# A change to a kernel

A Trainium2 kernel in raw Bass. Each change is traced through the code before it is run; then its result is given, and at the end why.

## The inputs

From the reference program:

~~~python
D_MODEL = 2048
BATCH = 1
SEQ = 256
DEPTH = 1
CHUNK = 64
HEAD_DIM = 64
T5_HEADS = 16
A_HEADS = T5_HEADS
A_KV_HEADS = 2
A_WINDOW_CHUNKS = 2
A_WIDTH = A_HEADS * HEAD_DIM
B_HEADS = T5_HEADS
B_WIDTH = B_HEADS * HEAD_DIM
B_LATENT = 256
IDX_HEADS = 8
IDX_DIM = 64
TOPK_MAX = 256
B_QBLOCK = 128
C_HEADS = 16
C_WIDTH = C_HEADS * HEAD_DIM
C_PREV_CHUNKS = 8
C_REL_MAX = 256
C_REL_SIZE = CHUNK + C_REL_MAX
T5_PAST_BUCKETS = 24
T5_FUT_BUCKETS = 8
T5_BUCKETS = T5_PAST_BUCKETS + T5_FUT_BUCKETS
T5_PAST_EXACT = 12
T5_FUT_EXACT = 4
T5_MAX_DIST = 128
RMS_EPS = 1e-6
NEG = -1e30
PROJ_SIZES = (
    A_WIDTH, A_KV_HEADS * HEAD_DIM, A_KV_HEADS * HEAD_DIM, A_WIDTH,
    B_WIDTH, B_LATENT, IDX_HEADS * IDX_DIM, IDX_DIM, IDX_HEADS, B_WIDTH,
    C_WIDTH, C_WIDTH, C_WIDTH, C_WIDTH,
    D_MODEL, D_MODEL, D_MODEL,
)
PROJ_COLS = sum(PROJ_SIZES)
kernel_name = "hybrid_chunk_causal_swa_dsa_chunkattn"
_drawn_inputs = setup_inputs
def setup_inputs(seed: int = 0) -> dict:
    key = jax.random.key(seed)
    ks = jax.random.split(key, 14)
    f32 = jnp.float32
    nrm = lambda k, shape, scale: jax.random.normal(k, shape, f32) * scale
    return {
        "x": nrm(ks[0], (BATCH, SEQ, D_MODEL), 1.0),
        "ln_g": 1.0 + nrm(ks[1], (DEPTH, D_MODEL), 0.02),
        "w_in": nrm(ks[2], (DEPTH, D_MODEL, PROJ_COLS), D_MODEL ** -0.5),
        "ckv_g": 1.0 + nrm(ks[3], (DEPTH, B_LATENT), 0.02),
        "w_uk": nrm(ks[4], (DEPTH, B_HEADS, HEAD_DIM, B_LATENT), B_LATENT ** -0.5),
        "w_uv": nrm(ks[5], (DEPTH, B_HEADS, B_LATENT, HEAD_DIM), B_LATENT ** -0.5),
        "sink": nrm(ks[6], (DEPTH, A_HEADS), 0.5),
        "c_rel_bias": nrm(ks[7], (DEPTH, C_HEADS, C_REL_SIZE), 0.2),
        "t5_bias": nrm(ks[8], (T5_HEADS, T5_BUCKETS), 0.2),
        "w_pa": nrm(ks[9], (DEPTH, A_WIDTH, D_MODEL), A_WIDTH ** -0.5),
        "w_pb": nrm(ks[10], (DEPTH, B_WIDTH, D_MODEL), B_WIDTH ** -0.5),
        "w_pc": nrm(ks[11], (DEPTH, C_WIDTH, D_MODEL), C_WIDTH ** -0.5),
        "w_o": nrm(ks[12], (DEPTH, D_MODEL, D_MODEL), D_MODEL ** -0.5),
        "final_g": 1.0 + nrm(ks[13], (D_MODEL,), 0.02),
    }
def setup_inputs(seed=0):
    import zlib
    import numpy as np
    out = dict(_drawn_inputs(seed))
    spreads = {}
    factors = {'ln_g': 5.729,
     'ckv_g': 8.0,
     'sink': 8.0,
     'c_rel_bias': 6.318,
     't5_bias': 4.189,
     'final_g': 2.779}
    for name, (base, spread) in spreads.items():
        noise = np.random.default_rng([zlib.crc32(name.encode()), seed]).standard_normal(out[name].shape)
        drawn = base * np.exp(spread * noise) if base else spread * noise
        out[name] = __import__('jax').numpy.asarray(drawn.astype(out[name].dtype))
    for name, factor in factors.items():
        out[name] = (out[name] * factor).astype(out[name].dtype)
    return out
~~~

## The kernel

This version passes the check below. Parts that the changes do not touch are left out, as marked.

~~~python
import math
from contextlib import ExitStack
import numpy as np
import concourse.bass as bass
from concourse import mybir
from concourse.alu_op_type import AluOpType as ALU
F32 = mybir.dt.float32
F32R = mybir.dt.float32r
ACT = mybir.ActivationFunctionType
P = 128
SEQ, D = 256, 2048
NT = SEQ // P
KT = D // P
HD = 64
BW = 1024
LAT = 256
IH = 8
CH = 512
EPS, NEG = 1e-6, -1e30
TAKEN = -3e38
SROW = 3 * P
NPAIR = 24
SIZES = dict(qa=1024, ka=128, va=128, za=1024, qb=1024, ckv=256, iq=512, ik=64, iw=8, zb=1024,
# ... lines 24 to 34 stand in the diff
        if k == "S":
            pieces += [(part, summed) for part in ("11 22", "21 12", "U1 U3", "U2 U4")]
            summed += 1
        else:
            pieces.append((("p 11 22", "p 21 12")[plain % 2], n + plain // 2))
            plain += 1
    return pieces
BANK = (0, 6, 2, 3, 5, 4, 1, 7)
# ... lines 43 to 46 left out
CHUNKS = ([("kvc", 0, 0), ("v", 0, 0), ("v", 0, 1), ("iq", 0, 0), ("ka", 0, 0)] + quarters("q", 0)
# ... lines 48 to 50 left out
          + branch(0) + branch(1) + branch(2) + [("o", 0, 0), ("G", 3, 0), ("o", 0, 3)])
KINDS = [k for k, _, _ in CHUNKS]
PIECES = [{"uk": 1, "uv": 1, "kvc": 8, "iq": 8, "v": 8, "g": 8, "o": 8}.get(k, 4) if k != "G" else len(group_pieces(b, u)) for k, b, u in CHUNKS]
FIRST = np.cumsum([0] + PIECES).tolist()
NPIECE = FIRST[-1]
AT = {key: c for c, key in enumerate(CHUNKS)}
END = {key: FIRST[c + 1] for key, c in AT.items()}
PART = {FIRST[c] + j: (c, j, part, i) for c, k in enumerate(KINDS) if k == "G" for j, (part, i) in enumerate(group_pieces(*CHUNKS[c][1:]))}
USES = {c: [(j, n) for j, (part, _) in enumerate(group_pieces(*CHUNKS[c][1:])) for n, _ in PRODUCTS[part]]
        for c, k in enumerate(KINDS) if k == "G"}
LAST_SUM = {c: max(j for j, n in USES[c] if n == 0) for c in USES}
# ... lines 62 to 69 left out
KW = 456
# ... lines 71 to 120 left out
def base(c):
    if KINDS[c] == "o":
        return 2
    return 2 * ((c - sums_of(c)) % 2)
# ... lines 125 to 134 left out
def hybrid_trunk(nc, x, x_t, w_s, bias, ckv_g, sink, final_g, out):
    x_v = x[0].rearrange("(t p) n -> p t n", p=P)
    out_v = out[0].rearrange("(t p) n -> p t n", p=P)
    with ExitStack() as ctx:
        def sb(name, shape, dt=F32):
            return ctx.enter_context(nc.sbuf_tensor(name, shape, dt))
        def sem(name):
            return ctx.enter_context(nc.semaphore(name))
# ... lines 143 to 145 left out
        hT = sb("hT", [P, KT, 2, SEQ], F32R)
# ... lines 147 to 171 left out
        ssq_o = sb("ssq_o", [P, NT, 5])
        ssq_f = sb("ssq_f", [P, NT])
        mean_f = sb("mean_f", [P, NT])
        mean_h = sb("mean_h", [P, NT])
        mean_sq = sb("mean_sq", [P, 3, NT])
# ... lines 177 to 202 left out
        h_hi, h_lo = hT[:, :, 0, :], hT[:, :, 1, :]
# ... lines 204 to 215 left out
        out_rows = blocks[:, 4 * BW:6 * BW], rows[:, 0:2 * BW]
        merged_v = merged[:, :].rearrange("p (t n) -> p t n", t=NT)
# ... lines 218 to 233 left out
        def x_cols(kt, n=1):
            return big[:, 16 + SEQ * kt:16 + SEQ * (kt + n)]
        pair = [ctx.enter_context(nc.psum_tensor(f"bank{n}", [P, 2, CH], F32)) for n in range(4)]
        bank = [pair[n // 2][:, n % 2, :] for n in range(8)]
# ... lines 238 to 252 left out
        used = sem("used")
# ... lines 254 to 261 left out
        h_summed = sem("h_summed")
# ... lines 263 to 285 left out
        mean_ready = sem("mean_ready")
# ... lines 287 to 317 left out
        mT_hi = sem("mT_hi")
        mT_lo = sem("mT_lo")
        sq_ready = sem("sq_ready")
        sum_ready = sem("sum_ready")
        gained = sem("gained")
        x_added = sem("x_added")
# ... lines 324 to 329 stand in the diff
            return [w[:, g % RING, 0:width(g)] for w in (w_hi, w_lo)]
        def source(g):
            if g in RAW_OF:
                return raw[:, RAW_OF[g] % RAWS, 0:width(g)]
            n = PART[g][2] == "U2 U4"
            return usum[:, SUMS.index(g - n) % 2, int(n), :]
# ... lines 336 to 343 left out
        def half_of_sums(k, again):
            return slice(2, NS_OUT if again else NS) if k else slice(0, 2)
# ... lines 346 to 361 left out
        def band_cols(p, half):
            cols = slice(HD * (p // 4), HD * (p // 4 + 1))
# ... lines 364 to 384 left out
        def _(sp):
# ... lines 386 to 403 left out
            for j in range(8):
# ... lines 405 to 407 left out
                if j < 2:
                    sp.dma_start(raw[:, j, 0:KW], w_s[j, :, 0:KW]).then_inc(raw_half[j], 16)
                    sp.dma_start(raw[:, j, KW:2 * KW], w_s[j, :, KW:2 * KW]).then_inc(raw_in[j], 16)
# ... lines 411 to 414 left out
            for g in range(8, NPIECE):
# ... lines 416 to 420 left out
                if g == FIRST[AT["P", 2, 1]]:
                    sp.wait_ge(yT_lo, 6)
                    sp.dma_start(x_res, x_v).then_inc(res_in, 16)
                    sp.wait_ge(used, END["P", 1, 3])
                    sp.dma_start(fin_g, final_g.rearrange("(a n) -> a n", a=1).to_broadcast([P, D])
                                 ).then_inc(fing_in, 16)
            for t in range(NT):
                for u, scaled, by_scalar in ((2, 1, 1), (0, 2, 1), (1, 2, 2), (3, 3, 2)):
                    cols = slice(CH * u, CH * (u + 1))
                    if t == 0 or u != 1:
                        sp.wait_ge(normed, 3 * t + scaled)
                        sp.wait_ge(by_act, 2 * t + by_scalar)
                        sp.dma_start(out_v[:, t, cols], x_res[:, t, cols]).then_inc(stored, 16)
            sp.wait_ge(stored, 16 * 8)
        @block.gpsimd
        def _(pool):
            def rms(n, src, width, count):
                pool.wait_ge(ssq_ready, count)
                nc.gpsimd.tensor_scalar(mean_sq[:, n, :], src, 1.0 / width, EPS, ALU.mult, ALU.add
                                        ).then_inc(mean_ready, 1)
                pool.wait_ge(mean_ready, n + 1)
# ... lines 442 to 449 left out
            nc.gpsimd.affine_select(out=ident[:, :], in_=ident[:, :], compare_op=ALU.not_equal, fill=1.0,
                                    base=0, pattern=[[-1, P]], channel_multiplier=1).then_inc(ident_ready, 1)
# ... lines 452 to 455 left out
            for p in range(NPAIR):
                if 8 <= p < 16:
# ... lines 458 to 460 left out
                    for h in range(2):
                        pool.dma_start(b[:, h, :], chosen[:, :], accum_op=ALU.add).then_inc(bm_ready, 16)
                    pool.wait_ge(bm_ready, 32 * (p - 7))
            for t in range(NT):
                pool.wait_ge(mean_ready, 3 + t)
# ... lines 466 to 468 left out
        def _(sc):
            def hi(g):
# ... lines 471 to 473 left out
                wait(sc, used, g - RING + 1)
                nc.scalar.activation(halves(g)[0], source(g), ACT.Copy).then_inc(hi_ready, 1)
            def attend(g):
# ... lines 477 to 492 left out
                for e in range(2):
                    p = scored_at(g - 2 - e) + e
                    if 0 <= p < NPAIR:
                        sc.wait_ge(top_ready, p + 1)
                        for h in (2 * e, 2 * e + 1):
                            for t in (1, 0):
                                s = scores[:, h, s_of(p, t)]
                                nc.scalar.activation(s, s, ACT.Exp, bias=neg_top[:, h, t:t + 1],
                                                     accum_out=expsum[:, h, t:t + 1]).then_inc(exp_ready, 1)
# ... lines 502 to 509 left out
            def hT_group(k):
                for kt in range(4 * k, 4 * k + 4):
                    sc.wait_ge(x_scaled, kt + 1)
                    nc.scalar.activation(h_hi[:, kt, :], x_cols(kt), ACT.Copy).then_inc(hT_hi, 1)
            def scaled(dst, src):
                return nc.scalar.activation(dst, src, ACT.Copy, scale=rstd[:, 0, 0:1])
            def carry(c, n, scale=1.0):
                sc.wait_ge(used, FIRST[c + 1])
                nc.scalar.activation(gate[:, n % 2, SEQ:CH] if KINDS[c] != "iq" else gate[:, n // 2, SEQ * (n % 2):SEQ * (n % 2 + 1)],
                                     bank[base(c) + n][:, SEQ:CH], ACT.Copy, scale=scale).then_inc(carried, 1)
            def yT_split(b, k):
# ... lines 521 to 523 left out
                else:
                    sc.wait_ge(s_lo_ready, 2)
                    wait(sc, used, b and END["P", 0, 3])
                nc.scalar.activation(y_split[b][0][:, 4 * k:4 * k + 4, :], qT[b][:, 4 * k:4 * k + 4, :], ACT.Copy
                                     ).then_inc(yT_hi, 1)
            def copy_chunk(c):
                kind, b, u = CHUNKS[c]
                src = bank[base(c)][:, :]
                sc.wait_ge(used, FIRST[c + 1])
# ... lines 533 to 537 left out
            def tanh_chunk(c):
                sc.wait_ge(used, FIRST[c + 1])
                sc.wait_ge(dve_evac, dves_before(c))
                for t in range(NT):
# ... lines 542 to 546 left out
                    nc.scalar.activation(dst, src, ACT.Tanh, scale=0.5).then_inc(tanh_ready, 1)
            def sums_hi(k, again=0):
                n = half_of_sums(k, again)
                sc.wait_ge(h_summed, 6 + 6 * again)
                if again:
                    sc.wait_ge(used, END["G", 2, 1])
# ... lines 553 to 555 left out
            def copy_sums(c):
                sc.wait_ge(used, FIRST[c] + LAST_SUM[c] + 1)
# ... lines 558 to 561 left out
            def tanh_sums(c, parts):
                for a in parts:
                    sc.wait_ge(g_final, NT * sums_of(c) + a // 2 + 1)
                    nc.scalar.activation(gx[:, a, :], gx[:, a, :], ACT.Tanh, scale=0.5).then_inc(tanh_ready, 1)
# ... lines 566 to 573 left out
            for g in range(2):
# ... lines 575 to 578 left out
                nc.scalar.activation(w_hi[:, g, 0:KW], raw[:, g, 0:KW], ACT.Copy).then_inc(hi_half, 1)
                sc.wait_ge(raw_in[g], 16)
                nc.scalar.activation(w_hi[:, g, KW:2 * KW], raw[:, g, KW:2 * KW], ACT.Copy).then_inc(hi_ready, 1)
            for c, (kind, b, u) in enumerate(CHUNKS):
                for j in range(PIECES[c]):
# ... lines 584 to 591 left out
                    if (kind, u) == ("v", 0) and 2 <= j < 6:
                        t, cols = j // 2 - 1, slice(D // 2 * (j % 2), D // 2 * (j % 2 + 1))
                        sc.wait_ge(x_in[t], 16)
                        nc.scalar.activation(x_rows[:, t, cols], x_rows[:, t, cols], ACT.Square,
                                             accum_out=ssq_x[:, t, j % 2:j % 2 + 1]).then_inc(sq_x, 1)
                    if (kind, u) == ("v", 0) and j == 7:
                        sc.wait_ge(used, END["kvc", 0, 0])
# ... lines 599 to 603 left out
                        scaled(ckv[:, 0, :], bank[0][:, 200:KW]).then_inc(act_evac, 1)
# ... lines 605 to 609 left out
                    if (kind, u) == ("v", 1) and j == 6:
                        sc.wait_ge(act_evac, 1)
                        sc.wait_ge(dve_evac, 1)
                        for t in range(NT):
                            nc.scalar.activation(gate[:, t, 0:LAT], ckv[:, t, :], ACT.Square,
                                                 accum_out=ssq_c[:, t:t + 1]).then_inc(ssq_ready, 1)
                    if kind == "iq" and j == 3:
                        sc.wait_ge(ckvT_ready, 1)
                        sc.wait_ge(used, END["v", 0, 1])
# ... lines 619 to 621 left out
                    if kind == "q" and b == 0:
                        n = 4 * u + j
                        if n in IDX_PAIR:
                            for h in (2 * IDX_PAIR[n], 2 * IDX_PAIR[n] + 1):
                                sc.wait_ge(idx_mm, h + 1)
                                wait(sc, idx_acc, 2 * (h - 1))
                                nc.scalar.activation(scores[:, h % 2, :], bank[4 + h % 4][:, 0:SROW], ACT.Relu,
                                                     scale=HD ** -0.5).then_inc(idx_relu, 1)
# ... lines 630 to 645 left out
                    if g == OUT_SUMS + 3:
                        for t in range(NT):
                            sc.wait_ge(sum_ready, t + 1)
                            nc.scalar.activation(merged_v[:, t, 0:CH], out_rows[t][:, 0:CH], ACT.Square,
                                                 accum_out=ssq_o[:, t, 0:1]).then_inc(sq_ready, 1)
                    if c == LAST_O and j in (3, 6):
                        t = j // 6
                        sc.wait_ge(sum_ready, 2 * t + 4)
                        nc.scalar.activation(merged_v[:, t, middle], out_rows[t][:, middle], ACT.Square,
                                              accum_out=ssq_o[:, t, 1:2]).then_inc(sq_ready, 1)
                if kind in ("v", "uv"):
                    copy_chunk(c)
                if kind in SUMMED + ("iq", "z"):
                    sc.wait_ge(dve_evac, dves_before(c))
                    for n in range(BLOCKS[kind]):
                        carry(c, n, HD ** -0.5 if kind == "q" else 1.0)
# ... lines 662 to 672 stand in the diff
                    nc.scalar.activation(x_res[:, t, cols], x_res[:, t, cols], ACT.Copy, scale=rstd[:, 2, t:t + 1]
                                         ).then_inc(by_act, 1)
            sc.wait_ge(by_act, 4)
            sc.dma_start(out_v[:, 1, CH:2 * CH], x_res[:, 1, CH:2 * CH]).then_inc(stored, 16)
        @block.vector
        def _(ve):
            def lo(g):
                if g >= NPIECE:
# ... lines 681 to 684 left out
            def attend(g):
# ... lines 686 to 693 left out
                for e in range(2):
                    p = scored_at(g - 1 - e) + e
                    if 0 <= p < NPAIR:
# ... lines 697 to 705 left out
                        for h in (2 * e, 2 * e + 1):
                            for t in (1, 0):
                                nc.vector.tensor_tensor_reduce(
                                    out=scores[:, h, s_of(p, t)], in0=bank[4 + h][:, s_of(p, t)],
                                    in1=bias_t[:, e, h % 2, s_of(p, t)], scale=1.0, scalar=-3.4e38, op0=ALU.add,
                                    op1=ALU.max, accum_out=top[:, h, t:t + 1]).then_inc(biased, 1)
# ... lines 712 to 737 left out
            def uT_group(j):
                for kt in (2 * j, 2 * j + 1):
                    ve.wait_ge(uT_hi, kt - 1)
                    nc.vector.scalar_tensor_tensor(
                        u_lo[:, kt, :], x_cols(kt), ln_gT[:, kt:kt + 1],
                        u_hi[:, kt, :].bitcast(F32), ALU.mult, ALU.subtract).then_inc(uT_lo, 1)
            def uT_first(e):
                ve.wait_ge(x0_in[e], 16)
                nc.vector.tensor_scalar(u_hi[:, e, :], x_cols(e), ln_gT[:, e:e + 1], None, ALU.mult).then_inc(uT_hi0, 1)
                ve.wait_ge(uT_hi0, e + 1)
                nc.vector.scalar_tensor_tensor(u_lo[:, e, :], x_cols(e), ln_gT[:, e:e + 1],
                                               u_hi[:, e, :].bitcast(F32), ALU.mult, ALU.subtract).then_inc(uT_lo, 1)
            def x_scale(k):
                for kt in range(4 * k, 4 * k + 4):
                    nc.vector.scalar_tensor_tensor(x_cols(kt), x_cols(kt), ln_gT[:, kt:kt + 1], rstd_row[:, :],
                                                   ALU.mult, ALU.mult).then_inc(x_scaled, 1)
            def hT_group(j):
                ve.wait_ge(used, FIRST[AT["v", 0, 1]] + j + 1)
                for kt in (2 * j, 2 * j + 1):
                    ve.wait_ge(hT_hi, kt + 1)
# ... lines 758 to 791 left out
            def copy_chunk(c):
                kind, b, u = CHUNKS[c]
                src = bank[base(c) + 1][:, :]
                ve.wait_ge(used, FIRST[c + 1])
# ... lines 796 to 801 left out
            def silu_chunk(c):
                for half in range(2):
                    ve.wait_ge(carried, sums_before(c) + half + 1)
                    nc.vector.tensor_tensor(gate[:, half, SEQ:CH], bank[base(c) + half][:, 0:SEQ],
                                            gate[:, half, SEQ:CH], ALU.add).then_inc(z_sum, 1)
                if KINDS[c + 1] == "z":
                    silu_product(c)
            def silu_product(c):
                _, b, u = CHUNKS[c]
                for half in range(2):
                    ve.wait_ge(tanh_ready, tanhs_before(c) + half + 1)
# ... lines 813 to 821 left out
            def merge_chunk(c):
                _, b, n = CHUNKS[c]
                late = KINDS[c + 1] == "G"
                ve.wait_ge(used, FIRST[c + 1])
                ve.wait_ge(tanh_ready, tanhs_before(c))
                half = gate_of(c)
                dst = merged_v[:, :, CH * n:CH * (n + 1)]
                acc = pair[base(c) // 2][:, :, :]
# ... lines 830 to 838 left out
            def add_late(c):
                _, b, n = CHUNKS[c]
                if b > 0:
                    half = gate_of(c)
                    ve.wait_ge(dve_evac, dves_before(c + 1))
                    dst = merged_v[:, :, CH * n:CH * (n + 1)]
                    nc.vector.tensor_tensor(dst, dst, half, ALU.add)
            def sum_13(g):
# ... lines 847 to 851 left out
                elif SUMS.index(g) == 1:
                    ve.wait_ge(pv_ready, NPAIR // 2)
                nc.vector.tensor_tensor(two(source(g)), two(source(g - 2)),
                                        other.unsqueeze(1).to_broadcast([P, 2, CH]), ALU.add).then_inc(u_first, 1)
            def sum_24(g):
                n = SUMS.index(g)
                u1, u24 = source(g)[:, 0:CH], source(g + 1)
                wait_source(ve, g - 2)
                wait_source(ve, g - 1)
                wait_source(ve, g)
                nc.vector.tensor_tensor(u24[:, 0:CH], u1, source(g - 2)[:, CH:2 * CH], ALU.add).then_inc(u_sum, 1)
                ve.wait_ge(u_sum, 2 * n + 1)
                nc.vector.tensor_tensor(u24[:, CH:2 * CH], u24[:, 0:CH], source(g - 1), ALU.add).then_inc(u_sum, 1)
            def h_add(k, again=0):
                ve.wait_ge(used, END["P", 2, 3] if again else END["uv", 0, 1])
                if again:
                    ve.wait_ge(mT_lo, 6)
                m = NS_OUT if again else NS
                n = slice(8 * k, 8 * k + m)
                nc.vector.tensor_tensor(h_sum[:, 0:m, k, :, :].rearrange("p n t s -> p n (t s)"),
                                        h_hi[:, n, :].bitcast(F32), h_lo[:, n, :].bitcast(F32), ALU.add
                                        ).then_inc(h_summed, 1)
            def h_combine(n, again=0):
                a11, a12, a21, a22 = (h_sum[:, 0:NS_OUT if again else NS, k, t, :] for t in range(2) for k in range(2))
                ve.wait_ge(h_summed, 6 * again + n + 2)
                if n == 0:
                    ins = nc.vector.tensor_tensor(a22, a21, a22, ALU.subtract)
                elif n == 1:
                    ins = nc.vector.tensor_tensor(a21, a11, a21, ALU.subtract)
                elif n == 2:
                    ins = nc.vector.tensor_tensor(a11, a22, a11, ALU.subtract)
                else:
                    ins = nc.vector.tensor_tensor(a12, a12, a11, ALU.add)
# ... lines 885 to 890 left out
            def combine(c, n):
                done = 4 * sums_of(c)
                s = sums_in(c)
                if n == 0:
                    ve.wait_ge(g_copied, 2 * sums_of(c) + 2)
                    nc.vector.tensor_tensor(s[2], s[0], bank[BANK[0]][:, :], ALU.add).then_inc(g_comb, 1)
                    ve.wait_ge(g_comb, done + 1)
                    nc.vector.tensor_tensor(s[1], s[1], s[2], ALU.subtract).then_inc(g_comb, 1)
                else:
# ... lines 900 to 902 left out
                    nc.vector.tensor_tensor(s[2], s[2], product, ALU.add).then_inc(g_comb, 1)
            def finish_sums(c):
                ve.wait_ge(used, FIRST[c + 1])
                ve.wait_ge(g_comb, 4 * sums_of(c) + 4)
                for t in range(NT):
                    rows_t = gx[:, 2 * t:2 * t + 2, :]
                    nc.vector.tensor_tensor(rows_t, rows_t, pair[2 + t][:, :, :], ALU.add).then_inc(g_final, 1)
            def transpose_lo(n):
                ve.wait_ge(mT_hi, n + 1)
                nc.vector.tensor_tensor(h_lo[:, 2 * n:2 * n + 2, :], two(bank[4 + n % 4][:, :]),
                                        h_hi[:, 2 * n:2 * n + 2, :].bitcast(F32), ALU.subtract).then_inc(mT_lo, 1)
            def add_x(t):
                ve.wait_ge(g_comb, 4 * sums_of(LAST_O))
                nc.vector.tensor_tensor(out_rows[t][:, middle], out_rows[t][:, middle], x_res[:, t, middle], ALU.add
                                        ).then_inc(x_added, 1)
            def finish_out(t):
                ve.wait_ge(used, FIRST[LAST_O])
                ve.wait_ge(x_added, t + 1)
                sums = out_rows[t][:, middle].rearrange("p (n s) -> p n s", n=2)
                nc.vector.tensor_tensor(sums, sums, pair[2 + t][:, :, :], ALU.add).then_inc(sum_ready, 2)
            def gain_out(t):
                ve.wait_ge(sum_ready, 2 * t + 4)
                nc.vector.tensor_tensor(x_res[:, t, middle], out_rows[t][:, middle], fin_g[:, middle], ALU.mult
                                        ).then_inc(gained, 1)
            def residual():
                c = AT["o", 0, 0]
                ve.wait_ge(used, FIRST[c + 1])
                ve.wait_ge(res_in, 16)
                for t in range(NT):
                    nc.vector.tensor_tensor(out_rows[t][:, 0:CH], bank[base(c) + t][:, :], x_res[:, t, 0:CH], ALU.add
                                            ).then_inc(sum_ready, 1)
            def gain_first():
                ve.wait_ge(fing_in, 16)
                for t in range(NT):
                    ve.wait_ge(sum_ready, t + 1)
# ... lines 938 to 941 left out
            for g in range(2):
# ... lines 943 to 948 left out
                nc.vector.tensor_tensor(w_lo[:, g, KW:2 * KW], raw[:, g, KW:2 * KW],
                                        w_hi[:, g, KW:2 * KW].bitcast(F32), ALU.subtract).then_inc(lo_ready, 1)
                if g == 0:
                    uT_group(1)
            for c, (kind, b, u) in enumerate(CHUNKS):
                for j in range(PIECES[c]):
# ... lines 955 to 972 left out
                    if (kind, u) == ("v", 0) and j == 7:
                        ve.wait_ge(used, END["kvc", 0, 0])
# ... lines 975 to 987 left out
                    if (kind, u) == ("v", 1) and j == 0:
                        ve.wait_ge(row_copied, 1)
                        ve.wait_ge(uT_lo, KT)
                        ve.wait_ge(uT_hi, KT - 2)
# ... lines 992 to 997 left out
                    if kind == "iq" and j == 1:
                        ve.wait_ge(rstd_ready, 2)
                        ve.wait_ge(ckvg_in, 16)
                        for t in range(NT):
                            nc.vector.scalar_tensor_tensor(ckv[:, t, :], ckv[:, t, :], rstd[:, 1, t:t + 1], ckvg,
                                                           ALU.mult, ALU.mult).then_inc(ckv_normed, 1)
# ... lines 1004 to 1007 left out
                    if kind == "q" and b == 0:
                        n = 4 * u + j
                        if n in IDX_PAIR:
                            for h in (2 * IDX_PAIR[n], 2 * IDX_PAIR[n] + 1):
# ... lines 1012 to 1015 left out
                                for t in (1, 0):
                                    w, cols = iw[:, t, h:h + 1], t_of(t)
                                    if h == 0:
                                        ins = nc.vector.tensor_scalar(work[:, cols], scores[:, 0, cols], w, None,
                                                                      ALU.mult)
                                    else:
                                        ins = nc.vector.scalar_tensor_tensor(work[:, cols], scores[:, h % 2, cols], w,
                                                                             work[:, cols], ALU.mult, ALU.add)
                                    ins.then_inc(idx_acc, 1)
                        if n == 9:
                            ve.wait_ge(idx_acc, 2 * IH)
                            ve.wait_ge(mask_ready, 2)
                            nc.vector.scalar_tensor_tensor(work[:, :], work[:, :], IH ** -0.5, causal[:, :],
# ... lines 1029 to 1041 stand in the diff
                    if g == OUT + 4:
                        h_add(1, 1)
                        for n in range(4):
                            h_combine(n, 1)
                    if g - OUT in (5, 6):
                        sums_lo(g - OUT - 5, 1)
                    if (kind, b, u) in rounds and j == 3:
                        select_round(rounds[kind, b, u])
                    if (kind, b, u) == ("k", 0, 0) and j == 1:
                        ve.wait_ge(round_done, 16)
                        nc.vector.tensor_scalar(chosen[:, :], work[:, :], TAKEN / 2, NEG, ALU.is_ge, ALU.mult
# ... lines 1053 to 1063 left out
                    if kind == "G" and j == 0 and KINDS[c - 1] == "P":
# ... lines 1065 to 1085 left out
                if kind == "ka":
# ... lines 1087 to 1091 left out
                    for group in range(2):
                        src = slice(HD * group, HD * (group + 1))
                        for dst in (slice(0, HD), slice(HD, P)):
                            ins = nc.vector.tensor_tensor(kT_a[dst, group, :], bank[0][src, 0:SEQ],
                                                          gate[src, 0, SEQ:CH], ALU.add)
# ... lines 1097 to 1103 left out
                if kind == "G" and b < 3:
                    finish_sums(c)
                if kind == "P" and KINDS[c + 1] != "G":
                    merge_chunk(c)
            c = AT["o", 0, 3]
            cols = slice(CH * 3, CH * 4)
            for t in range(NT):
                ve.wait_ge(sq_ready, 3 + t)
                nc.vector.tensor_tensor(ssq_f[:, t:t + 1], ssq_o[:, t, 0:1], ssq_o[:, t, 1:2], ALU.add
                                        ).then_inc(part_sum, 1)
# ... lines 1114 to 1135 stand in the diff
                for part in (slice(1024, 1280), slice(0, 512)):
                    nc.vector.tensor_scalar(x_res[:, t, part], x_res[:, t, part], r, None, ALU.mult
                                            ).then_inc(normed, 1)
                nc.vector.scalar_tensor_tensor(x_res[:, t, cols], out_rows[t][:, cols], r, fin_g[:, cols],
                                               ALU.mult, ALU.mult).then_inc(normed, 1)
                if t == 0:
                    gain_out(1)
        @block.tensor
        def _(pe):
            mm = nc.tensor.matmul
            def transpose(dst, src, n=P):
                return nc.tensor.transpose(dst, src, ident[0:n, 0:n])
            def after_uk(c):
                return KINDS[c - 1] == "uk" and CHUNKS[c - 2][:2] == ("q", 1)
            def banks_free(c):
                kind = KINDS[c - 2] if c >= 2 else None
# ... lines 1152 to 1160 left out
                if kind == "o":
                    pe.wait_ge(sum_ready, NT * (CHUNKS[c - 2][2] + 1))
                if KINDS[c] == "G":
                    pe.wait_ge(o_ready, 2 * NPAIR)
                if KINDS[c - 1] == "G":
                    pe.wait_ge(g_copied, 2 * sums_of(c))
                if kind == "G":
# ... lines 1168 to 1182 stand in the diff
                w = parts(g, KW)[w_part][:, e, :]
                for t in range(NT):
                    ins = mm(bank[t][:, 0:KW], x_part[:, kt, t * P:(t + 1) * P], w,
                             start=kt == 0 and w_part == 0 and x_part is u_hi, stop=kt == KT - 1 and w_part == 1)
                return ins
            def wide_run(g, c, j, n_kt, hl_t, last):
                n_blk = BLOCKS[KINDS[c]]
                wh, _ = parts(g, n_blk * P)
                by_block = j == 0 and after_uk(c)
                steps = [(e, n) for e in range(n_kt) for n in range(n_blk)]
                if by_block:
                    steps.sort(key=lambda step: step[1])
                for e, n in steps:
                    if by_block and (e, n) == (0, 1):
                        pe.wait_ge(dve_evac, dves_before(c - 1))
                    ins = mm(bank[base(c) + n][:, :], wh[:, e, n * P:(n + 1) * P], hl_t[:, n_kt * j + e, :, :],
                             start=j == 0 and e == 0, stop=last and e == n_kt - 1)
                return ins
            def narrow_run(g, c, j, n_kt, hl_t, last):
                n_blk = BLOCKS[KINDS[c]]
                _, wl = parts(g, n_blk * P)
                for e in range(n_kt):
                    for n in range(n_blk):
                        ins = mm(bank[base(c) + n][:, 0:SEQ], wl[:, e, n * P:(n + 1) * P], hl_t[:, n_kt * j + e, 0, :],
                                 start=False, stop=last and e == n_kt - 1)
                return ins
            def cols_product(c, j, hl_t):
                g = FIRST[c] + j
                n_kt = 2 if KINDS[c] in ("iq", "uk") else 4
# ... lines 1212 to 1221 left out
                ins.then_inc(used, 1)
            def product(c, j, hi_t, lo_t):
# ... lines 1224 to 1227 left out
                ins.then_inc(used, 1)
# ... lines 1229 to 1232 left out
            def block_product(n, left, w, half, start, stop):
                wh, wl = (v[:, CH * half:CH * (half + 1)] for v in w)
                acc = bank[BANK[n]][:, :]
# ... lines 1236 to 1238 left out
            def group_step(g):
                c, j, part, i = PART[g]
# ... lines 1241 to 1255 left out
                for (n, half), x in zip(PRODUCTS[part], left):
                    uses = [x for x, m in USES[c] if m == n]
                    if n in (2, 3) and j == uses[0] and b == 3:
                        pe.wait_ge(sum_ready, NT)
# ... lines 1260 to 1265 left out
                ins.then_inc(used, 1)
            def attend(i):
                q, odd = divmod(i, 2)
                if odd and q >= 0:
# ... lines 1270 to 1274 left out
                    if p == 8:
                        pe.wait_ge(act_evac, acts_before(AT["uv", 0, 1] + 1))
                        pe.wait_ge(dve_evac, dves_before(AT["uv", 0, 1] + 1))
                    if p == 16:
                        pe.wait_ge(act_evac, acts_before(AT["v", 0, 1] + 1))
                        pe.wait_ge(dve_evac, dves_before(AT["v", 0, 1] + 1))
# ... lines 1281 to 1296 left out
                if odd and p < NPAIR:
                    if p == 0:
                        pe.wait_ge(dve_evac, dves_before(AT["ka", 0, 0] + 1))
                        pe.wait_ge(dve_evac, dves_before(AT["q", 0, 3] + 1))
                        pe.wait_ge(idx_relu, IH)
                    if p == 8:
                        pe.wait_ge(dve_evac, dves_before(AT["uk", 0, 3] + 1))
                    if p == 16:
                        pe.wait_ge(dve_evac, dves_before(AT["k", 0, 3] + 1))
                    wait(pe, biased, 4 * p)
                    for t in (1, 0):
                        cols = s_of(p, t)
# ... lines 1309 to 1334 left out
            def transpose_merged(k):
                wait(pe, mT_lo, k - 3)
# ... lines 1337 to 1344 left out
            for g in range(2):
# ... lines 1346 to 1356 left out
                ins.then_inc(used, 1)
            for c, (kind, b, u) in enumerate(CHUNKS):
                banks_free(c)
                for j in range(PIECES[c]):
                    g = FIRST[c] + j
                    if g >= NPIECE - HELD:
# ... lines 1363 to 1365 left out
                        if g == NPIECE - 1:
                            ins.then_inc(row0_done, 1)
                    elif kind == "kvc":
                        if j > 1:
# ... lines 1370 to 1377 left out
                            ins.then_inc(used, 1)
# ... lines 1379 to 1412 left out
                    elif kind == "o":
                        if u == 0:
                            pe.wait_ge(mT_lo, j + 1)
# ... lines 1416 to 1420 left out
                    else:
                        product(c, j, h_hi, h_lo)
                    if g in SLOT_AT:
                        attend(SLOT_AT[g])
                    if kind == "q" and b == 0:
                        n = 4 * u + j
                        if n in IDX_AT:
                            first = 4 * IDX_AT.index(n)
                            pe.wait_ge(dve_evac, dves_before(AT["iq", 0, 0] + 1))
# ... lines 1430 to 1432 left out
                            for t in (1, 0):
                                for h in range(first, first + 4):
                                    r = slice(HD * (h % 2), HD * (h % 2 + 1))
                                    ins = mm(bank[4 + h % 4][:, t_of(t)], iqT[r, h // 2, t * P:(t + 1) * P],
# ... lines 1437 to 1439 left out
                    if (kind, b, u) == ("P", 2, 3) and j < 3:
                        pe.wait_ge(dve_evac, dves_before(c))
                        transpose_merged(2 * j)
                        transpose_merged(2 * j + 1)
                    if kind == "o" and u == 0 and j == 1:
                        pe.wait_ge(dve_evac, dves_before(c))
# ... lines 1446 to 1453 stand in the diff
    f = {k: np.asarray(v) for k, v in inputs.items()}
    w_in = f["w_in"][0]
    w_p = [f[n][0] for n in ("w_pa", "w_pb", "w_pc")]
    uk = f["w_uk"][0].transpose(2, 0, 1).reshape(LAT, BW)
    uv = f["w_uv"][0].transpose(1, 0, 2).reshape(LAT, BW)
    zq = [COL["qa"], COL["qb"], COL["qc"]], [COL["za"], COL["zb"], COL["zc"]], [COL["ga"], COL["gb"], COL["gc"]]
    w_s = np.zeros((len(LOADED), P, 1024), np.float32)
    for c, (kind, b, u) in enumerate(CHUNKS):
        if kind == "G":
            w = w_in[:, zq[2][b] + BW * u:zq[2][b] + BW * (u + 1)] if b < 3 else f["w_o"][0][:, CH:3 * CH]
            w = w.reshape(2, 8, P, 2, CH)
            for j, (part, i) in enumerate(group_pieces(b, u)):
                if part[0] != "U":
                    k = int("21 12" in part)
                    w_s[RAW_OF[FIRST[c] + j]] = np.concatenate([w[k, i, :, 0], w[1 - k, i, :, 1]], 1)
            continue
        if kind == "kvc":
            w = np.concatenate([w_in[:, COL[n]:COL[n] + SIZES[n]] for n in ("ik", "iw", "va", "ckv")], 1)
        elif kind == "ka":
            w = w_in[:, COL["ka"]:COL["ka"] + P]
        elif kind in ("P", "o", "uk", "uv"):
# ... lines 1475 to 1515 left out
~~~

## The check

Each version is built for the chip and then run in the instruction-level simulator with its race detector on. The run must end, and the outputs must be finite and agree with the reference within bounds. A version can fail by a data race, a semaphore race, a deadlock, NaN or inf, wrong values, a read of memory that it has not written, or a refusal by the build. The simulator fills memory that was never written with NaN and refuses most reads of bytes that still belong to an earlier tile. The race detector takes semaphore waits and drains, with what follows from them, as order. Queue order serves between TensorE's matmuls and transposes, except in the row-tile case below; on another engine it does not order a compute instruction's write after an earlier compute instruction's read, whatever the distance. It also counts as data races, when nothing orders them, two engines on one PSUM bank and 32-partition quadrant, reads included; two matmuls from different row tiles of one tiling mode into one bank and quadrant; and two Pool instructions in which different Q7 cores both read or both write the same 16 partitions, the cores being counted from each operand's start partition. A wait on an engine's compute instruction covers its earlier compute instructions. Most reads of SBUF or PSUM bytes last written under another tensor's name are refused, padding included.

## Change 1, to the kernel above

~~~diff
--- before.py
+++ after.py
@@ -24,11 +24,11 @@
              qc=1024, kc=1024, vc=1024, zc=1024, ga=2048, gb=2048, gc=2048)
 COL = dict(zip(SIZES, np.cumsum([0] + list(SIZES.values())[:-1]).tolist()))
 NS = 5
-NS_OUT = 4
+NS_OUT = 5
 def branch(b):
     return [("G", b, 0), ("P", b, 0), ("P", b, 1), ("G", b, 1), ("P", b, 2), ("P", b, 3)]
 def group_pieces(b, u):
-    order = "hShShhShShhh" if b == 3 else "hShShShShSh"
+    order = "hShShShShSh"
     n = order.count("S")
     pieces, summed, plain = [], 0, 0
     for k in order:
@@ -324,6 +324,7 @@
         normed = sem("normed")
         by_act = sem("by_act")
         row0_done = sem("row0_done")
+        half_done = sem("half_done")
         part_sum = sem("part_sum")
         part_mean = sem("part_mean")
         def halves(g):
@@ -662,11 +663,6 @@
                 if kind == "z" and KINDS[c + 1] == "z":
                     tanh_chunk(c)
             for t in range(NT):
-                for half in range(2):
-                    sc.wait_ge(sum_ready, NT * (3 + t) + half + 1)
-                    part = slice(CH * 3 + SEQ * half, CH * 3 + SEQ * (half + 1))
-                    nc.scalar.activation(merged_v[:, t, part], out_rows[t][:, part], ACT.Square,
-                                         accum_out=ssq_o[:, t, 3 + half:4 + half]).then_inc(sq_ready, 1)
                 sc.wait_ge(gained, 3 + t)
                 sc.wait_ge(rstd_ready, 3 + t)
                 for cols in (slice(1280, 1536), slice(512, 1024)):
@@ -1029,13 +1025,12 @@
                                                            ALU.mult, ALU.add).then_inc(idx_score, 1)
                     if g == OUT_SUMS + 6:
                         gain_first()
-                    if (kind, b) == ("G", 3) and j == LAST_SUM[c] + 3:
-                        for t in range(NT):
-                            add_x(t)
                     if c == LAST_O:
-                        if j in (0, 5):
+                        if j in (0, 3):
+                            add_x(j // 3)
+                        if j in (1, 5):
                             finish_out(j // 5)
-                        if j == 1:
+                        if j == 2:
                             gain_out(0)
                     if g == OUT + 3:
                         h_add(0, 1)
@@ -1114,22 +1109,23 @@
                 ve.wait_ge(part_sum, t + 1)
                 nc.vector.tensor_scalar(mean_f[:, t:t + 1], ssq_f[:, t:t + 1], 1.0 / D, EPS, ALU.mult, ALU.add
                                         ).then_inc(part_mean, 1)
-                if t == 0:
-                    ve.wait_ge(row0_done, 1)
-                else:
-                    ve.wait_ge(used, NPIECE)
                 for half in range(2):
                     part = slice(CH * 3 + SEQ * half, CH * 3 + SEQ * (half + 1))
+                    if t == 0:
+                        ve.wait_ge(row0_done, 1)
+                    elif half == 0:
+                        ve.wait_ge(half_done, 1)
+                    else:
+                        ve.wait_ge(used, NPIECE)
                     nc.vector.tensor_tensor(out_rows[t][:, part], bank[base(c) + t][:, SEQ * half:SEQ * (half + 1)],
                                             x_res[:, t, part], ALU.add).then_inc(sum_ready, 1)
-                ve.wait_ge(part_mean, 2 * t + 1)
-                ve.wait_ge(sq_ready, 5 + 2 * t)
-                nc.vector.tensor_scalar(mean_h[:, t:t + 1], ssq_o[:, t, 3:4], 1.0 / D, mean_f[:, t:t + 1],
-                                        ALU.mult, ALU.add).then_inc(part_mean, 1)
-                ve.wait_ge(part_mean, 2 * t + 2)
-                ve.wait_ge(sq_ready, 6 + 2 * t)
-                nc.vector.tensor_scalar(mean_sq[:, 2, t:t + 1], ssq_o[:, t, 4:5], 1.0 / D, mean_h[:, t:t + 1],
-                                        ALU.mult, ALU.add).then_inc(mean_ready, 1)
+                    ve.wait_ge(sum_ready, NT * (3 + t) + half + 1)
+                    ve.wait_ge(part_mean, 2 * t + half + 1)
+                    so_far, mean = (mean_f, mean_h) if half == 0 else (mean_h, mean_sq[:, 2, :])
+                    nc.vector.tensor_tensor_reduce(
+                        out=merged_v[:, t, part], in0=out_rows[t][:, part], in1=out_rows[t][:, part], scale=1.0 / D,
+                        scalar=so_far[:, t:t + 1], op0=ALU.mult, op1=ALU.add, accum_out=mean[:, t:t + 1]
+                    ).then_inc(part_mean if half == 0 else mean_ready, 1)
                 ve.wait_ge(rstd_ready, 3 + t)
                 ve.wait_ge(gained, 3 + t)
                 r = rstd[:, 2, t:t + 1]
@@ -1168,15 +1164,14 @@
                     pe.wait_ge(g_final, NT * sums_of(c))
             def parts(g, n):
                 return [w.rearrange("p (k n) -> p k n", n=n) for w in halves(g)]
-            def rows_step(g, c, e, kt, n_kt, hi_t, lo_t, ts=range(NT)):
-                cols = KW if KINDS[c] == "kvc" else CH
-                wh, wl = parts(g, cols)
+            def rows_step(g, c, e, kt, n_kt, hi_t, lo_t, ts=range(NT), cols=slice(0, CH)):
+                wh, wl = parts(g, CH)
                 for t in ts:
                     xh, xl = hi_t[:, kt, t * P:(t + 1) * P], lo_t[:, kt, t * P:(t + 1) * P]
-                    acc = bank[base(c) + t][:, 0:cols]
-                    mm(acc, xh, wh[:, e, :], start=kt == 0, stop=False)
-                    mm(acc, xh, wl[:, e, :], start=False, stop=False)
-                    ins = mm(acc, xl, wh[:, e, :], start=False, stop=kt == n_kt - 1)
+                    acc = bank[base(c) + t][:, cols]
+                    mm(acc, xh, wh[:, e, cols], start=kt == 0, stop=False)
+                    mm(acc, xh, wl[:, e, cols], start=False, stop=False)
+                    ins = mm(acc, xl, wh[:, e, cols], start=False, stop=kt == n_kt - 1)
                 return ins
             def first_step(g, e, x_part, w_part):
                 kt = 2 * g + e
@@ -1446,8 +1441,14 @@
                         transpose_merged(6)
                         transpose_merged(7)
             for g in range(NPIECE - HELD, NPIECE):
+                c = AT["o", 0, 3]
+                if g == NPIECE - 1:
+                    for e in range(2):
+                        ins = rows_step(g, c, e, 2 * (g - FIRST[c]) + e, KT, h_hi, h_lo, (1,), slice(0, SEQ))
+                    ins.then_inc(half_done, 1)
                 for e in range(2):
-                    ins = rows_step(g, AT["o", 0, 3], e, 2 * (g - FIRST[AT["o", 0, 3]]) + e, KT, h_hi, h_lo, (1,))
+                    ins = rows_step(g, c, e, 2 * (g - FIRST[c]) + e, KT, h_hi, h_lo, (1,),
+                                    slice(0 if g < NPIECE - 1 else SEQ, CH))
                 ins.then_inc(used, 1)
 _INS = ["x", "x_t", "w_s", "bias", "ckv_g", "sink", "final_g"]
 def packed(inputs):
~~~

### Trace

1. Hunks, in order.
   - `NS_OUT` goes 4 to 5, and the `b == 3` order string becomes the common one. This touches `group_pieces`, `PIECES`, `LAST_SUM`, `h_sum`, and the slices in `h_add`, `h_combine` and `half_of_sums`.
   - New semaphore `half_done`.
   - ScalarE tail: the two Square activations per row are removed, and with them `ssq_o` columns 3 and 4, four `sq_ready` increments and their `sum_ready` waits.
   - VectorE: `add_x` moves from the last G chunk to `LAST_O` pieces 0 and 3, `finish_out` to 1 and 5, `gain_out(0)` to 2.
   - VectorE tail: row 1 waits on `half_done` for half 0 and on `used` for half 1. `tensor_tensor_reduce` now forms the mean.
   - `rows_step` takes a column slice and drops the `kvc` width.
   - PE tail: the last piece of row 1 runs as columns 0:256, then 256:512.

2. Group pieces. The order `"hShShShShSh"` has five S and six h. S gives 5 × 4 = 20 pieces with `summed` 0..4. The h entries take `n + plain // 2` = 5, 5, 6, 6, 7, 7 with alternating parts. That is 26 pieces, and each kt index 0..7 is covered. The old string gave 16 + 8 = 24. `PIECES`, `FIRST`, `PART` and `USES` derive from the same function, and `packed` enumerates it too, so weights and products agree.

3. Does `h_add(k, 1)` with m = 5 read finished data? Its slices are `slice(8 * k, 8 * k + m)`: 0:5 for k = 0 and 8:13 for k = 1. `transpose_lo(n)` writes `h_lo[:, 2 * n:2 * n + 2, :]` and raises `mT_lo`. The wait is `ve.wait_ge(mT_lo, 6)`, which covers kt 0..11. With m = 4 the k = 1 slice stopped at 11. It now reaches kt 12, which belongs to n = 6 and needs `mT_lo` 7. PE issues `transpose_merged(6)` at the first o chunk, j == 1. The place of VectorE's `transpose_lo(6)` is among lines left out, as are any further waits between it and `h_add(1, 1)`. The printed wait is one short, and queue order on VectorE does not make a read after write safe, as the Trainium skill's VectorE page warns. This is a strong suspicion, not fully closed, because another `mT_lo` wait may stand in unprinted lines.

4. `half_done`: the only increment is `ins.then_inc(half_done, 1)` at `g == NPIECE - 1`, and the only wait is VectorE's for 1. Counts agree, with no second incrementer.

5. ScalarE removal. `sq_ready` now gets 2 from `OUT_SUMS + 3` and 2 from `LAST_O` j 3 and 6: total 4. The remaining waits are `3 + t` = 3 and 4. The 5, 6, 7, 8 waits are removed along with the increments. `ssq_o` columns 3 and 4 have no remaining printed reader. This part closes.

6. Moved VectorE calls. In issue order: `add_x(0)` at j 0, `finish_out(0)` at j 1, `gain_out(0)` at j 2, `add_x(1)` at j 3, `finish_out(1)` at j 5. `x_added` becomes 1 before the wait for 1, and 2 before the wait for 2. `sum_ready` is 2 after `residual`, 4 after `finish_out(0)`, 6 after `finish_out(1)`. ScalarE at j 3 wants 4 and at j 6 wants 6, and both suppliers' own waits are on `used`, `g_comb` and `x_added`. Could `gain_out(0)` overwrite `x_res` middle before `add_x(0)` has read it? It waits `sum_ready` 4, which follows `finish_out(0)`, which waited `x_added` 1. That closes. `gained` reaches 2, 3, 4 in the same order as before. No cycle appears.

7. Tail counters. For t = 0 the halves raise `sum_ready` to 7 and 8, and the new waits `NT * (3 + t) + half + 1` are 7 and 8. For t = 1 both are 9 and 10. `part_mean`: mean_f gives 1, half 0 waits 1 and raises 2, half 1 waits 2. Row 1 gives 3, 4 with waits 3 and 4. `mean_ready` goes from 2 to 3 and 4, matching the Pool waits `3 + t`.

8. The new reduce. Does it give the mean? Following the existing call's form (`scale`, initial `scalar`, op0, op1), it yields so_far + Σ x²/D, and `mean_f` already holds EPS and the earlier columns. Half 1 starts from `mean_h`, ordered by `part_mean`. Both tensor inputs are the same SBUF slice, so they share a start quadrant. A `[P, 1]` scalar is an operand form VectorE can read according to the Trainium skill's VectorE page; whether this builder's call accepts one for the initial value is not printed. `merged_v` columns 1536:2048 are scratch whose PE transposes were consumed through `mT_hi` earlier.

9. `rows_step` now always uses CH. Would a `kvc` call break on 912 columns? The `kvc` accumulation uses `first_step`, with `parts(g, KW)` and `stop=kt == KT - 1 and w_part == 1`, so it spans all 16 kt. The lines 1370 to 1377 are left out, but that stop flag fits `kvc` never using `rows_step`.

10. PE tail in the last piece. `base(c)` for "o" is 2, and t = 1, so the accumulator is `bank[3]`, one 2 KiB bank of 512 fp32 on all 128 partitions. PE first runs six matmuls on `bank[3][:, 0:256]`, with kt 14 and 15 and no start, raising `half_done`. It then runs, with no wait between, six matmuls on `bank[3][:, 256:512]` and raises `used`. Accumulation itself is sound: start is false and the column sets are disjoint.

11. VectorE at t = 1, half 0: `ve.wait_ge(half_done, 1)`, then `tensor_tensor` reads `bank[base(c) + t][:, 0:256]`, which is bank 3, all quadrants. Is that read ordered against PE's second-half matmuls into bank 3? The wait covers only instructions up to the `half_done` increment. `used` NPIECE is awaited only at half 1, after the read was issued. In the other direction PE has no wait after `half_done`. So nothing orders the read with the writes to columns 256:512. The columns differ, but the bank and all four quadrants are shared. The Trainium skill's PSUM page says such a pair collides whether or not the bytes overlap, and the check counts it as a data race.

12. Row 0 does not have this: `row0_done` follows all row-0 matmuls in bank 2, and the tail loop for row 1 writes bank 3. So only row 1 half 0 collides.

13. Weighing. Step 11 holds on every schedule from printed lines alone: VectorE reads bank 3 while PE may write bank 3. Step 3 is a possible earlier ordering fault, of the same kind if unprinted lines do not cover kt 12. A builder refusal of the pointer initial value in step 8 is a lesser possibility. No deadlock was found. The forecast is a data race, the bank 3 conflict being the certain one.

Verdict before the run: it fails with a data race (chance of passing: 3 in 100).

### Result

The version failed with a data race.

~~~text
RaceCondition: Single-core race (core 0)
READ(hT) without proper synchronization with prior op WRITE(hT) which is DVE instruction #1219, but this READ is only synchronized with DVE instructions through #1215.
Prior Instruction I-5189 : DVE TensorTensor wait:S[mT_hi]>=7 out=[dt.float32r@hT_set+6400:[[8192, 128], [512, 2], [1, 256]]] in=[dt.float32@bank3_set:[[1024, 128], [1, 512]], dt.float32@hT_set+6144:[[8192, 128], [512, 2], [1, 256]]] op=AluOpType.subtract  update:S[mT_lo]++1
Current Instruction I-5201 : DVE TensorTensor wait:S[mT_lo]>=6 out=[dt.float32@h_sum_set+256:[[2560, 128], [512, 5], [1, 256]]] in=[dt.float32@hT_set+4096:[[8192, 128], [512, 5], [1, 256]], dt.float32@hT_set+4352:[[8192, 128], [512, 5], [1, 256]]] op=AluOpType.add  update:S[h_summed]++1
~~~

## Trying a fix

Step 3 found this fault: I-5201 is `h_add(1, 1)`, reading kt 8 to 12 after `mT_lo` 6, while I-5189, `transpose_lo(6)`, writes kt 12 and raises it to 7. The repair must wait for 7 there. Step 11's bank 3 conflict also needs an order, supplied by a PE wait.

~~~diff
--- before.py
+++ after.py
@@ -862,5 +862,5 @@
                 ve.wait_ge(used, END["P", 2, 3] if again else END["uv", 0, 1])
                 if again:
-                    ve.wait_ge(mT_lo, 6)
+                    ve.wait_ge(mT_lo, 6 + k)
                 m = NS_OUT if again else NS
                 n = slice(8 * k, 8 * k + m)
@@ -1447,4 +1447,5 @@
                         ins = rows_step(g, c, e, 2 * (g - FIRST[c]) + e, KT, h_hi, h_lo, (1,), slice(0, SEQ))
                     ins.then_inc(half_done, 1)
+                    pe.wait_ge(sum_ready, NT * 4 + 1)
                 for e in range(2):
                     ins = rows_step(g, c, e, 2 * (g - FIRST[c]) + e, KT, h_hi, h_lo, (1,),
~~~

I-5189 precedes I-5201 in VectorE's order, so waiting for 7 cannot block its own supplier. PE now waits for `sum_ready` 9, raised by VectorE's read of row 1's first half, which needs `half_done` but not the last `used`; increment 10 follows that `used`. No cycle is seen. The remaining risks are left-out lines tied to the old piece order and the initial value of the new reduce, so a pass is likely but not assured. Chance of passing: 82 in 100.

The patched version stopped with an error in the simulator.

~~~text
RuntimeError: I-10943: start=False matmul into bank1 outside an open accumulation group in that PSUM bank (none started, already stopped, or the data belongs to another group): missing start=True?
~~~

### A second try, on top of the first

The run shows that the `hT` race is gone and another fault that it hid now shows. `bank1` is `pair[1]`, so it holds banks 2 and 3. In the last piece `rows_step` runs kt 15 on columns 0:256 of bank 3 with `stop=kt == n_kt - 1`, which closes the bank's group. The six matmuls on columns 256:512 follow with `start=False`; I-10943 is likely the first. Step 10 took this for sound. The column split set it off. The last piece's second half needs its own group, without an open group being read. Bank 4 serves: `finish_out(0)` has read it once `sum_ready` is 4. VectorE then adds bank 3's closed half and bank 4's in turn. Bank 3 takes no write after `half_done`, so the PE wait for 9 can go.

~~~diff
--- before.py
+++ after.py
@@ -1116,8 +1116,11 @@
                     elif half == 0:
                         ve.wait_ge(half_done, 1)
-                    else:
+                    product, other = bank[base(c) + t][:, SEQ * half:SEQ * (half + 1)], x_res[:, t, part]
+                    if t == 1 and half == 1:
+                        nc.vector.tensor_tensor(out_rows[t][:, part], product, other, ALU.add).then_inc(x_added, 1)
+                        ve.wait_ge(x_added, NT + 1)
                         ve.wait_ge(used, NPIECE)
-                    nc.vector.tensor_tensor(out_rows[t][:, part], bank[base(c) + t][:, SEQ * half:SEQ * (half + 1)],
-                                            x_res[:, t, part], ALU.add).then_inc(sum_ready, 1)
+                        product, other = bank[4][:, SEQ:CH], out_rows[t][:, part]
+                    nc.vector.tensor_tensor(out_rows[t][:, part], product, other, ALU.add).then_inc(sum_ready, 1)
                     ve.wait_ge(sum_ready, NT * (3 + t) + half + 1)
                     ve.wait_ge(part_mean, 2 * t + half + 1)
@@ -1447,8 +1450,16 @@
                         ins = rows_step(g, c, e, 2 * (g - FIRST[c]) + e, KT, h_hi, h_lo, (1,), slice(0, SEQ))
                     ins.then_inc(half_done, 1)
-                    pe.wait_ge(sum_ready, NT * 4 + 1)
-                for e in range(2):
-                    ins = rows_step(g, c, e, 2 * (g - FIRST[c]) + e, KT, h_hi, h_lo, (1,),
-                                    slice(0 if g < NPIECE - 1 else SEQ, CH))
+                    pe.wait_ge(sum_ready, 2 * NT)
+                    wh, wl = parts(g, CH)
+                    acc = bank[4][:, SEQ:CH]
+                    for e in range(2):
+                        kt = 2 * (g - FIRST[c]) + e
+                        xh, xl = h_hi[:, kt, P:2 * P], h_lo[:, kt, P:2 * P]
+                        mm(acc, xh, wh[:, e, SEQ:CH], start=e == 0, stop=False)
+                        mm(acc, xh, wl[:, e, SEQ:CH], start=False, stop=False)
+                        ins = mm(acc, xl, wh[:, e, SEQ:CH], start=False, stop=e == 1)
+                else:
+                    for e in range(2):
+                        ins = rows_step(g, c, e, 2 * (g - FIRST[c]) + e, KT, h_hi, h_lo, (1,))
                 ins.then_inc(used, 1)
 _INS = ["x", "x_t", "w_s", "bias", "ckv_g", "sink", "final_g"]
~~~

Bank 3's group ends before `half_done`, and bank 4's group has its own start and stop, so no matmul runs outside a group. VectorE's reads of bank 3 no longer meet a PE write there. `x_added` 3 orders the two adds; `sum_ready` still ends at 10. The new risks are a left-out use of bank 4 and the reduce's initial value, not yet seen to give right sums. A pass is likely. Chance of passing: 80 in 100.

The patched version passed the check.

The run confirms that the check passes with `6 + k` and the two separate accumulation groups together; the patched version was not run on a chip. `6 + k` supplies the missing order, and the use of bank 4 keeps PE out of bank 3 while VectorE reads it. The separate `start` and `stop` flags meet a rule of the simulator; they repair no sum that trn2 would have got wrong. Neither hunk was tested alone. The two-half tail and the `tensor_tensor_reduce` calls stay. It gives up a single accumulator for row 1's second half: that half now needs bank 4, PE's wait for `sum_ready` 4 and one more VectorE add.

## Why change 1 failed

The rule that decides the first fault is the check's: semaphore waits give order, VectorE queue order does not order a read after a write. With m = 4 the k = 1 slice ended at kt 11, which the wait for 6 covered.

The second fault is a rule of the simulator: in this kernel a matmul with `start=False` needs an open group in its bank, and a `stop` on some of the bank's columns closes it for the same partitions. Before the change each matmul of row 1's last piece spanned all 512 columns, so nothing followed the `stop`. On trn2 `last_mm` has no observable effect, so this split alone would still accumulate there.

Step 11's overlap falls under the check's rule on one bank and quadrant. Before the change VectorE waited for `used` NPIECE before either half, so PE had finished with bank 3.

On a chip, VectorE's page measures stale reads after a write with no semaphore, but says one intervening VectorE operation removes that. I-5189 and I-5201 are not adjacent in the printed ids, and the operations between are not all printed, so harm is unclear.

The trace in hindsight. The fault first reported was found in step 3 but ranked second; step 13 rests the forecast on step 11, a different pair. Step 3 is the deciding one, and the message settles its doubt: no unprinted wait covers kt 12. Step 11's overlap follows from printed lines, but no run reported it: the first stopped before it, and both tries ordered or removed it. Step 10 called the accumulation sound because start is false and the columns are disjoint; it did not follow the `stop` at kt 15 of the first half, which the first try exposed. Step 8's doubt about the pointer `scalar` is settled: the build did not refuse the call, and the patched version, which keeps it, gave values within bounds. Step 9 rested on left-out lines.

To carry over. When a constant widens a slice over tiles that semaphore increments announce one group at a time, recompute the last index read and the increment that covers it for every loop value, and compare it with the wait. When a matmul is split by columns within one bank, follow the start and stop flags of each part too.
